# A change to a kernel

A Trainium2 kernel in raw Bass. Each change is traced through the code before it is run; then its result is given, and at the end why.

## The inputs

From the reference program:

~~~python
D_MODEL = 2048
BATCH = 1
SEQ = 256
DEPTH = 1
DEC_BATCH = 8
DEC_SEQ = 4
PAST_LEN = 2048
PAGE_SIZE = 128
N_META = 16
ATTN_WIDTH = D_MODEL // 2
N_HEADS = 8
HEAD_DIM = ATTN_WIDTH // N_HEADS
N_KV_HEADS = 4
ROT_DIM = HEAD_DIM // 4
N_IDX_HEADS = 8
IDX_DIM = 64
IDX_ROT_DIM = IDX_DIM // 4
TOPK_MAX = 256
POOL_WIDTH = D_MODEL - ATTN_WIDTH
POOL_WINDOWS = (2, 4, 8, 16)
POOL_GROUP = POOL_WIDTH // len(POOL_WINDOWS)
POOL_CTX = max(POOL_WINDOWS) - 1
MIX_WIDTH = ATTN_WIDTH + POOL_WIDTH
D_FF = 5632
CONV_WIDTH = 3
ROPE_THETA = 500000.0
Q_BLOCK = 128
LN_EPS = 1e-5
DEEPNORM_ALPHA = (2.0 * DEPTH) ** 0.25
DEEPNORM_BETA = (8.0 * DEPTH) ** -0.25
IN_SIZES = (N_HEADS * HEAD_DIM, N_KV_HEADS * HEAD_DIM, N_KV_HEADS * HEAD_DIM,
            N_IDX_HEADS * IDX_DIM, IDX_DIM, N_IDX_HEADS, POOL_WIDTH)
IN_WIDTH = sum(IN_SIZES)
IN_OFFSETS = tuple(int(o) for o in np.cumsum(IN_SIZES)[:-1])
kernel_name = "hymba_dsa_pool_convffn_deepnorm_step"
~~~

The reference program's inputs, by name, type and shape:

~~~text
x_prompt: float32 [1, 256, 2048]
x_sample: float32 [8, 4, 2048]
cache_k: float32 [1, 160, 128, 4, 128]
cache_v: float32 [1, 160, 128, 4, 128]
cache_idx_k: float32 [1, 160, 128, 64]
state_pool: float32 [1, 8, 15, 1024]
state_conv: float32 [1, 8, 2, 11264]
page_table: int32 [8, 16]
meta_tokens: float32 [16, 2048]
w_in: float32 [1, 2048, 3656]
w_pool: float32 [1, 4, 256, 256]
pool_scale: float32 [1, 1024]
w_out: float32 [1, 2048, 2048]
ln1_g: float32 [1, 2048]
ln1_b: float32 [1, 2048]
w_up: float32 [1, 2048, 11264]
conv_w: float32 [1, 3, 11264]
conv_b: float32 [1, 11264]
w_down: float32 [1, 5632, 2048]
ln2_g: float32 [1, 2048]
ln2_b: float32 [1, 2048]
~~~

## The kernel

This version passes the check below. Parts that the changes do not touch are left out, as marked.

~~~python
import numpy as np
import concourse.bass as bass
from concourse import mybir
from contextlib import ExitStack
D = 2048
META, SEQ, DB, DQ = 16, 256, 8, 4
TP = META + SEQ
TS = DB * DQ
T = TP + TS
NH, KVH, HD = 8, 4, 128
IH, ID = 8, 64
PAST, PAGE = 2048, 128
NPG = PAST // PAGE
NPAGES = DB * NPG
# ... lines 15 to 23 left out
SCALE = HD ** -0.5
NEG = float(np.finfo(np.float32).min)
FAR = 1.0e30
KB = D // 128
# ... lines 28 to 33 left out
IKW = ID + IH
IN0, NIN = IK0 + 2, 6
OUT0, NOUT = IN0 + 8 * NIN, 4
UP0, NUP = OUT0 + 8 * NOUT, DFF // 256
DN0, NDN = UP0 + 8 * NUP, 4
DNC = FB // CK
END = DN0 + DNC * NDN
POOL_LO = (IN0 + 8, OUT0)
LO_GAP = POOL_LO[1] - POOL_LO[0]
# ... lines 43 to 49 stand in the diff
U_EXT = 2 + TP + DB * (2 + DQ) + 4
US0 = 2 + TP
UO = 2 + TP + DB * (2 + DQ) - 2
TOK = ((0, 128), (128, 128), (256, 16), (272, 32))
PQ = ((0, 128, 128, 0), (128, 128, 256, 128), (256, 16, 272, 384))
# ... lines 55 to 62 left out
def back(c):
    return 2 if c < 2 else 3
def loads(n):
# ... lines 66 to 71 stand in the diff
          yT, kT_out, vT_out, ikT_out, pT_out, cT_out):
    f32, f32r, i32 = mybir.dt.float32, mybir.dt.float32r, mybir.dt.int32
    ALU, ACT, AX = mybir.AluOpType, mybir.ActivationFunctionType, mybir.AxisListType
    at = [-(-nc.sbuf_base // 32) * 32]
    def region(size):
        start = at[0]
        at[0] += -(-size // 32) * 32
        return start
    def put(name, shape, dt=f32, where=None):
        if where is None:
            where = region(4 * int(np.prod(shape[1:])))
        return nc.alloc_sbuf_tensor_at(name, shape, dt, offset=where)
# ... lines 84 to 92 stand in the diff
    w_hi = put("w_hi", [128, RING, CK * CW], f32r)
    w_lo = put("w_lo", [128, RING, CK * CW], f32r)
    ident = put("ident", [128, 128])
    ones = put("ones", [128, 128])
# ... lines 97 to 99 left out
    tiny = put("tiny", [128, 16])
    top8 = put("top8", [128, 8])
    pt_sb = put("pt_sb", [1, NPAGES], i32)
    sel_sb = put("sel_sb", [128, 2, TS])
    wsel = put("wsel", [128, 2, TS])
# ... lines 105 to 110 left out
    score = put("score", [TS, PAST + TS], f32, r1)
    work = put("work", [TS, PAST + TS], f32, r1 + 4 * (PAST + TS))
# ... lines 113 to 118 left out
    k_ring = put("k_ring", [128, KR, 512], f32, r2)
    v_ring_k = put("v_ring_k", [128, KR, 512], f32, r2)
    z1 = put("z1", [128, KB, T], f32, r2)
    r3 = region(2 * 8 * T * 4)
    ik_a = put("ik_a", [128, DB, 4, PAGE], f32, r3)
    pooled = put("pooled", [128, 8, T], f32, r3)
    wp_sb = put("wp_sb", [128, 4, 2, 256], f32, r3 + 8 * T * 4)
    a_hi = put("a_hi", [128, 8, T], f32r, r3)
    a_lo = put("a_lo", [128, 8, T], f32r, r3 + 8 * T * 4)
    r4 = region(8 * P_EXT * 4)
    iq_t = put("iq_t", [128, 4, T], f32, r4)
# ... lines 130 to 140 stand in the diff
    v_t = put("v_t", [128, KVH, T], f32, r6)
    prob = put("prob", [128, 3, TP], f32, r6)
    prob_t = put("prob_t", [128, 3, TP], f32, r6 + 3264)
# ... lines 144 to 149 stand in the diff
    p_score = put("p_score", [128, 656])
    assert at[0] <= nc.sbuf_usable_end, at[0]
    at[0] = second
# ... lines 153 to 163 left out
    with ExitStack() as ctx:
        G = ctx.enter_context(nc.psum_tensor("G", [128, 4, 512], f32))
        A = ctx.enter_context(nc.psum_tensor("A", [128, 4, 512], f32))
        def sem(name):
            return ctx.enter_context(nc.semaphore(name))
        raw_in = [sem(f"raw_in{r}") for r in range(RING)]
        consts_in, late_in, pages_in, ctx_in = sem("consts_in"), sem("late_in"), sem("pages_in"), sem("ctx_in")
        ik_in = [sem("ik_in_a"), sem("ik_in_b")]
        k_in = [sem(f"k_in{r}") for r in range(KR)]
        v_in = [sem(f"v_in{r}") for r in range(VR)]
        x_again, pool_in, conv_in = sem("x_again"), sem("pool_in"), sem("conv_in")
        rows_out, v_out = sem("rows_out"), sem("v_out")
        hi_done, lo_dve, lo_pool, chunk_used = sem("hi_done"), sem("lo_dve"), sem("lo_pool"), sem("chunk_used")
        tile_done, g_free = sem("tile_done"), sem("g_free")
        preset = sem("preset")
        ik_proj, ik_kept, ik_roped, ik_twice = sem("ik_proj"), sem("ik_kept"), sem("ik_roped"), sem("ik_twice")
        iq_roped, iq_packed = sem("iq_roped"), sem("iq_packed")
        iw_turned, wtok_kept, wsel_kept = sem("iw_turned"), sem("wtok_kept"), sem("wsel_kept")
        s_raw, s_relu, s_sum, s_kept = sem("s_raw"), sem("s_relu"), sem("s_sum"), sem("s_kept")
        p_raw, p_relu, p_acc, p_causal = sem("p_raw"), sem("p_relu"), sem("p_acc"), sem("p_causal")
        q_roped, k_roped, v_turned, v_kept = sem("q_roped"), sem("k_roped"), sem("v_turned"), sem("v_kept")
        qk_kept, k_used = sem("qk_kept"), sem("k_used")
        new_done, new_kept = sem("new_done"), sem("new_kept")
        windowed, pool_mm, m_high, m_split = sem("windowed"), sem("pool_mm"), sem("m_high"), sem("m_split")
# ... lines 188 to 197 stand in the diff
        ctx_put, tail_put, conv_a, conv_v, silu_done, gated_done = (
            sem("ctx_put"), sem("tail_put"), sem("conv_a"), sem("conv_v"), sem("silu_done"), sem("gated_done"))
        h_high, h_split, residual = sem("h_high"), sem("h_split"), sem("residual")
        dve_own, act_own, pool_own = sem("dve_own"), sem("act_own"), sem("pool_own")
# ... lines 202 to 207 left out
        def wait_used(eng, n):
            if n >= IQ0:
                eng.wait_ge(chunk_used, n + 1 - IQ0)
# ... lines 211 to 218 left out
        def _(sp):
# ... lines 220 to 232 left out
            def page_number(j):
                return sp.value_load(pt_sb[0:1, j:j + 1], min_val=0, max_val=NPHYS - 1)
# ... lines 235 to 253 left out
            def load_k(j):
                if j == 0:
                    sp.wait_ge(s_sum, 10)
                    sp.wait_ge(wsel_kept, 2)
# ... lines 258 to 274 stand in the diff
                sp.dma_start(dst, v_cache[bass.ds(r, 1)].rearrange("a p n -> p (a n)")).then_inc(v_in[slot], 16)
            for n in range(IN0 + 8, IN0 + 18):
                load_chunk(n, w_in[(n - IN0) // 8, :, (n - IN0) % 8])
# ... lines 278 to 281 left out
            for j in range(KR):
                load_k(j)
            for s in range(2, 6):
# ... lines 285 to 289 left out
                for j in range(KR + 32 * (s - 2), min(KR + 32 * (s - 1), NPAGES)):
                    load_k(j)
            sp.wait_ge(k_roped, 4)
            sp.dma_start(kT_out, k_t[:]).then_inc(rows_out, 16)
            sp.wait_ge(g_free, 4 * 5)
            sp.dma_start(vT_out, v_t[:]).then_inc(v_out, 16)
            sp.dma_start(wp_sb[:], w_pool).then_inc(pool_in, 16)
            sp.wait_ge(g_free, 4 * 7)
            sp.dma_start(pT_out, p_ext[:, :, P_OUT:P_EXT]).then_inc(rows_out, 16)
# ... lines 299 to 305 stand in the diff
            def steady(i, first, c, src):
                sp.wait_ge(lo_dve, i * 8 + (first + c - back(c) + 1 - LO_GAP))
                sp.dma_start(raw[:, c % RING, :], src).then_inc(raw_in[c % RING], 16)
            with sp.Fori(1, NOUT) as i:
                for c in range(8):
                    steady(i, OUT0, c, w_out[bass.ds(i, 1), :, c].rearrange("a p n -> p (a n)"))
# ... lines 312 to 334 left out
        def _(pe):
# ... lines 336 to 339 left out
            def chunk(c, rhs, k0, blocks, tile_free=None):
                for j in range(4):
                    if tile_free is not None:
                        tile_free(j)
                    for k in range(CK):
# ... lines 345 to 347 left out
                        mm = three(G[:, j, 0:T], hi, lo, xh, xl, k0 + k == 0, k0 + k == blocks - 1)
# ... lines 349 to 359 left out
            for c in range(2):
                wait_lo(pe, IK0 + c)
                for k in range(8):
                    hi, lo = w_hi[:, c, IKW * k:IKW * k + IKW], w_lo[:, c, IKW * k:IKW * k + IKW]
                    mm = three(A[0:IKW, 0, 0:T], hi, lo, *x_parts(8 * c + k), c + k == 0, c == 1 and k == 7)
# ... lines 365 to 373 left out
            def score_sum(e, c):
# ... lines 375 to 378 left out
                for g in range(2):
                    mm = pe.matmul(G[0:TS, c, :], wsel[:, g, :], relu_s[:, e % 2, g, :],
# ... lines 381 to 383 left out
            for e, c in enumerate(rounds):
# ... lines 385 to 391 left out
                for g in range(2):
                    for m in range(4):
                        b = 4 * g + m
                        mm = pe.matmul(A[32 * m:32 * m + 32, 2 * (e % 2) + g, :],
# ... lines 396 to 398 left out
                    mm.then_inc(s_raw, 1)
# ... lines 400 to 402 left out
            for g in range(2):
                for m in range(4):
                    b = 4 * g + m
                    mm = pe.matmul(A[32 * m:32 * m + 32, 0, 32 * g:32 * g + 32],
                                   iq_s[0:64, DQ * b:DQ * b + DQ, :], ik_d[0:64, TP:T], start=True, stop=True)
            mm.then_inc(s_raw, 1)
# ... lines 409 to 411 left out
            for g in range(2):
                mm = pe.matmul(G[0:TS, 0, 0:TS], wsel[:, g, :], relu_s[:, 0, g, 0:TS], start=g == 0, stop=g == 1)
                mm.then_inc(s_sum, 1)
            pe.wait_ge(iq_roped, 4)
            for u in range(24):
# ... lines 417 to 422 left out
                o = 64 * (h % 2)
                pe.matmul(A[0:n, u % 4, 0:keys], iq_t[o:o + 64, h // 2, t0:t0 + n], ik_d[o:o + 64, 0:keys],
# ... lines 425 to 452 stand in the diff
            slab(5, IN0 + 32)
            pe.wait_ge(new_kept, 1)
            for a, (t0, n) in enumerate(TOK):
                if a >= 2:
                    pe.wait_ge(v_kept, a - 1)
                for h in range(KVH):
                    mm = pe.transpose(A[0:n, 2 + a % 2, 128 * h:128 * h + 128], v_t[:, h, t0:t0 + n], ident[:])
                mm.then_inc(v_turned, 1)
            sample_scores(4)
            sample_scores(5)
            slab(6, IN0 + 40)
            sample_scores(6)
# ... lines 465 to 471 stand in the diff
                a = 2 * (n % 2)
                for i, out in enumerate((A[:, a, 0:128], A[:, a + 1, 0:256], A[0:16, a, 128:400])):
                    t0, rows, keys, _ = PQ[i]
                    pe.matmul(out, q_t[:, n, t0:t0 + rows], k_t[:, n // 2, 0:keys],
                              start=True, stop=True).then_inc(pa_s, 1)
            def prompt_apply(n):
                for i in range(3):
                    t0, rows, keys, _ = PQ[i]
# ... lines 480 to 482 left out
                    for kt in range(i + 1):
                        kn = min(128, keys - 128 * kt)
                        out = G[0:kn, kt, t0:t0 + rows] if kt < 2 else G[0:kn, 1, 400:400 + rows]
                        mm = pe.transpose(out, prob[0:rows, i, 128 * kt:128 * kt + kn], ident[0:rows, 0:rows])
                    mm.then_inc(pa_t, 1)
# ... lines 488 to 491 left out
                h = 128 * (n // 2)
                pe.matmul(out, v_tok[:, 0, h:h + 128], prob_t[:, 0, :], start=True, stop=False)
# ... lines 494 to 504 stand in the diff
                if g == 0:
                    pe.wait_ge(g_free, 4 * 7)
                if g >= 2:
                    pe.wait_ge(m_split, 2 * g - 2)
                for e in range(2):
                    for c in range(2):
# ... lines 511 to 551 stand in the diff
            pe.wait_ge(sa_lo, 1)
            pe.wait_ge(m_split, 8)
            with pe.Fori(0, NOUT) as i:
                for c in range(8):
                    pe.wait_ge(lo_dve, i * 8 + (OUT0 + c + 1 - LO_GAP))
                    free = (lambda j: pe.wait_ge(g_free, i * 4 + (4 * (SLAB_OUT - 1) + j + 1))) if c == 0 else None
                    chunk(c, mix_parts, CK * c, KB, free)
            def norm(z, tmp, done, round_):
                for k in range(KB):
                    pe.wait_ge(g_free, done + k + 1)
                    mm = pe.matmul(A[:, 1, 0:T], ones[:], z[:, k, :], start=k == 0, stop=k == KB - 1)
                mm.then_inc(mean_mm, 1)
                for k in range(KB):
                    pe.wait_ge(squared, KB * round_ + k + 1)
                    mm = pe.matmul(A[:, 2, 0:T], ones[:], tmp[:, 2 + k % 2, :], start=k == 0, stop=k == KB - 1)
                    mm.then_inc(var_mm, 1)
# ... lines 568 to 588 left out
        def _(pool):
            pool.memset(ones[:], 1.0).then_inc(preset, 1)
            pool.memset(tiny[:, 15:16], EPS).then_inc(preset, 1)
            for i, (t0, n, keys, col) in enumerate(PQ):
                pool.wait_ge(p_acc, 8 * i + 8)
# ... lines 594 to 601 stand in the diff
                pool.tensor_tensor(w_lo[:, c], raw[:, c], w_hi[:, c].bitcast(f32), ALU.subtract).then_inc(lo_pool, 1)
            pool.wait_ge(x1_lo, KB)
            pool.wait_ge(rows_out, 48)
            pool.wait_ge(v_out, 16)
            pool.memset(u_ext[:], 0.0).then_inc(preset, 1)
            pool.wait_ge(preset, 4)
# ... lines 608 to 628 left out
        def _(act):
# ... lines 630 to 674 left out
            act.activation(wtok[:, 0:2].rearrange("p a h -> p (a h)"), A[:, 1, 0:16], ACT.Copy,
                           scale=w_scale).then_inc(wtok_kept, 1)
            act.activation(wtok[0:16, 2], A[0:16, 1, 16:24], ACT.Copy, scale=w_scale).then_inc(wtok_kept, 1)
            for e in range(4):
                for g in range(2):
                    act.wait_ge(s_raw, 2 * e + g + 1)
                    if e >= 2:
                        act.wait_ge(s_sum, 2 * e - 2)
                    act.activation(relu_s[:, e % 2, g, :], A[:, 2 * (e % 2) + g, :], ACT.Relu).then_inc(s_relu, 1)
            act.wait_ge(s_raw, 9)
# ... lines 685 to 687 left out
            for u in range(24):
# ... lines 689 to 692 left out
                act.activation(relu_p[0:n, u % 4, 0:keys], A[0:n, u % 4, 0:keys], ACT.Relu).then_inc(p_relu, 1)
# ... lines 694 to 696 left out
                hi(n)
                hi(n + 1)
# ... lines 699 to 706 stand in the diff
                hi(IN0 + 16 + c)
            next_two(IN0 + 24)
            for j in range(4):
                wait_tile(act, 3, j)
                act.activation(k_t[:, j], G[:, j, 0:T], ACT.Copy).then_inc(g_free, 1)
# ... lines 712 to 717 left out
            act.wait_ge(q_roped, NH)
            for j in range(4):
# ... lines 720 to 733 stand in the diff
            for c in range(3, 8):
                hi(IN0 + 32 + c)
            next_two(IN0 + 40)
            def keep_p(s, m0):
                for j in range(4):
# ... lines 739 to 741 left out
                    act.activation(p_ext[:, m0 + j, CTX:CTX + TP], G[:, j, 0:TP], ACT.Copy).then_inc(act_own, 1)
                    act.activation(samples(p_ext[:, m0 + j, PS0:P_EXT], CTX + DQ, CTX, DQ),
                                   G[:, j, TP:T].rearrange("p (b q) -> p b q", q=DQ), ACT.Copy).then_inc(g_free, 1)
            keep_p(5, 0)
            for a, (t0, n) in enumerate(TOK):
                act.wait_ge(v_turned, a + 1)
                act.activation(v_tok[0:n, a, :], A[0:n, 2 + a % 2, :], ACT.Copy).then_inc(v_kept, 1)
# ... lines 749 to 753 left out
            next_two(OUT0)
            keep_p(6, 4)
            keep_scores(6)
# ... lines 757 to 766 stand in the diff
                    act.activation(prob[0:rows, i, 0:keys], prob[0:rows, i, 0:keys], ACT.Exp,
                                   bias=tiny[0:rows, 3 + i:4 + i], scale=SCALE,
                                   accum_out=tiny[0:rows, 6 + i:7 + i]).then_inc(pa_e, 1)
                if n:
                    act.wait_ge(pa_o, n)
                act.wait_ge(pa_t, 3 * n + 3)
                for i in range(3):
                    if i == 0:
                        act.activation(prob_t[:, 0, 0:128], G[:, 0, 0:128], ACT.Copy).then_inc(pa_tk, 1)
                    elif i == 1:
                        act.activation(prob_t[:, 0:2, 128:256], G[:, 0:2, 128:256], ACT.Copy).then_inc(pa_tk, 1)
                    else:
                        act.activation(prob_t[:, 0:2, 256:TP], G[:, 0:2, 256:TP], ACT.Copy).then_inc(act_own, 1)
# ... lines 780 to 792 stand in the diff
                par = (ln1_sb, ln2_sb)[round_]
                for k in range(KB):
# ... lines 795 to 799 left out
                act.activation(tmp[:, 1], A[:, 2, 0:T], ACT.Sqrt, bias=tiny[:, 15:16],
                               scale=1.0 / D).then_inc(sd_done, 1)
                for k in range(KB):
                    act.wait_ge(scaled, KB * round_ + k + 1)
                    act.activation(z[:, k], z[:, k], ACT.Identity, scale=par[:, 0, k:k + 1],
                                   bias=par[:, 1, k:k + 1]).then_inc(normed, 1)
                    if split:
                        act.wait_ge(normed, KB * round_ + k + 1)
                        act.activation(x_hi[:, k], z[:, k], ACT.Copy).then_inc(x1_hi, 1)
# ... lines 809 to 813 left out
            act.wait_ge(preset, 4)
            with act.Fori(0, NUP) as i:
# ... lines 816 to 827 left out
                for n in range(UP0 + 10, UP0 + 14):
                    for j in {UP0 + 10: (0, 1), UP0 + 11: (2, 3)}.get(n, ()):
# ... lines 830 to 835 left out
                        act.activation(conv[:, j, 0:UO], u_ext[:, j, 0:UO], ACT.Identity,
                                       scale=cp_sb[:, t, 0:1].rearrange("p a w -> p (a w)"),
                                       bias=cp_sb[:, t, 3:4].rearrange("p a w -> p (a w)")).then_inc(conv_a, 1)
# ... lines 839 to 853 left out
        def _(dve):
            own = [0]
            def then(ins):
                own[0] += 1
                ins.then_inc(dve_own, 1)
                dve.wait_ge(dve_own, own[0])
# ... lines 860 to 902 left out
            for u in range(24):
                i, h = u // IH, u % IH
                _, n, keys, col = PQ[i]
                view, part, w = p_score[0:n, col:col + keys], relu_p[0:n, u % 4, 0:keys], wtok[0:n, i, h:h + 1]
# ... lines 907 to 924 left out
            def top_mask(src, buf, k, step):
# ... lines 926 to 931 left out
                for n, o in enumerate(range(0, width, step)):
# ... lines 933 to 935 left out
                    then(dve.tensor_tensor_scan(cs, src[:, o:o + m], src[:, o:o + m], start, ALU.add, ALU.max))
                    then(dve.scalar_tensor_tensor(out=src[:, o:o + m], in0=cs, scalar=c[:, 1:2], in1=src[:, o:o + m],
                                                  op0=ALU.is_le, op1=ALU.mult))
            dve.wait_ge(iq_roped, 4)
            rope_heads(q_t, range(4), q_roped, 4)
            for i, (_, n, keys, col) in enumerate(PQ):
                dve.wait_ge(p_causal, i + 1)
                dve.wait_ge(q_roped, 4)
                src, buf = p_score[0:n, col:col + keys], p_work[0:n, col:col + keys]
                last = TOPK_P // 8 - 1
                top_rounds(src, buf, range(last + 1), 0, last)
                top_mask(src, buf, TOPK_P, keys)
# ... lines 948 to 953 stand in the diff
            dve.wait_ge(q_roped, NH)
            rope_heads(k_t, range(4), k_roped, 12)
            top_rounds(score[:], work[:], range(4, 16), 0, last)
            def windows(m):
# ... lines 958 to 961 left out
                for lv in range(m // 2 + 1):
                    s, b = 2 ** lv, 2 ** (lv + 1) - 1
                    then(dve.tensor_tensor(win[:, lv % 2, b:P_EXT], a[:, b:P_EXT], a[:, b - s:P_EXT - s], ALU.add))
# ... lines 965 to 967 left out
                then(dve.scalar_tensor_tensor(out=pooled[:, m, 16:TP], in0=a[:, CTX + 16:CTX + TP], scalar=1.0 / w,
                                              in1=x[:, CTX + 16:CTX + TP], op0=ALU.mult, op1=ALU.subtract))
                then(dve.tensor_tensor(pooled[:, m, 0:16], o, x[:, CTX:CTX + 16], ALU.subtract))
                dve.scalar_tensor_tensor(out=pooled[:, m, TP:T].rearrange("p (b q) -> p b q", q=DQ),
                                         in0=samples(a[:, PS0:P_EXT], CTX + DQ, CTX, DQ), scalar=1.0 / w,
                                         in1=samples(x[:, PS0:P_EXT], CTX + DQ, CTX, DQ),
                                         op0=ALU.mult, op1=ALU.subtract).then_inc(windowed, 1)
                dve.wait_ge(windowed, m + 1)
            dve.wait_ge(late_in, 64)
            dve.wait_ge(k_roped, KVH)
            for m in range(4):
# ... lines 979 to 998 stand in the diff
                a = 2 * (n % 2)
                banks = (A[:, a, 0:128], A[:, a + 1, 0:256], A[0:16, a, 128:400])
                dve.wait_ge(pa_s, 3 * n + 3)
                for i, (t0, rows, keys, col) in enumerate(PQ):
                    if n:
                        dve.wait_ge(pa_t, 3 * (n - 1) + i + 1)
                    then(dve.tensor_tensor_reduce(prob[0:rows, i, 0:keys], banks[i], p_score[0:rows, col:col + keys],
                                                  1.0, NEG, ALU.add, ALU.max, tiny[0:rows, i:i + 1]))
                    dve.tensor_scalar(tiny[0:rows, 3 + i:4 + i], tiny[0:rows, i:i + 1], -SCALE, None,
                                      ALU.mult).then_inc(pa_m, 1)
                for i, (t0, rows, keys, col) in enumerate(PQ):
                    dve.wait_ge(pa_e, 3 * n + i + 1)
                    then(dve.reciprocal(tiny[0:rows, 9 + i:10 + i], tiny[0:rows, 6 + i:7 + i]))
                    dve.tensor_scalar(prob[0:rows, i, 0:keys], prob[0:rows, i, 0:keys], tiny[0:rows, 9 + i:10 + i],
                                      None, ALU.mult).then_inc(pa_n, 1)
                if n:
                    dve.wait_ge(pa_hi, n)
                    dve.tensor_tensor(a_lo[:, n - 1, 0:TP], G[:, 2 + (n - 1) % 2, 0:TP],
                                      a_hi[:, n - 1, 0:TP].bitcast(f32), ALU.subtract).then_inc(pa_lo, 1)
# ... lines 1018 to 1058 stand in the diff
            dve.wait_ge(x_again, 16)
            for s in range(NOUT):
                for n in range(OUT0 + 8 * s + 8, OUT0 + 8 * s + 10):
                    lo(n)
                for j in range(4):
                    wait_tile(dve, SLAB_OUT + s, j)
                    k = 4 * s + j
                    dve.scalar_tensor_tensor(out=z1[:, k], in0=z1[:, k], scalar=ALPHA, in1=G[:, j, 0:T],
                                             op0=ALU.mult, op1=ALU.add).then_inc(g_free, 1)
                for n in range(OUT0 + 8 * s + 10, OUT0 + 8 * s + (16 if s < 3 else 11)):
                    lo(n)
            def norm(z, tmp, round_, split):
                dve.wait_ge(mean_mm, round_ + 1)
                then(dve.tensor_scalar(tmp[:, 0], A[:, 1, 0:T], 1.0 / D, None, ALU.mult))
                for k in range(KB):
                    dve.tensor_tensor(z[:, k], z[:, k], tmp[:, 0], ALU.subtract).then_inc(centred, 1)
# ... lines 1075 to 1077 left out
                for k in range(KB + 1):
                    if k < KB:
                        dve.tensor_tensor(z[:, k], z[:, k], tmp[:, 0], ALU.mult).then_inc(scaled, 1)
# ... lines 1081 to 1142 left out
def constants():
    f = np.float32
    ident = np.eye(128, dtype=f)
# ... lines 1146 to 1167 left out
def kernel(x_prompt, x_sample, cache_k, cache_v, cache_idx_k, state_pool, state_conv, page_table,
# ... lines 1169 to 1188 left out
    ident, e8, sel, new, rope, count = constants()
    ins = dict(
# ... lines 1191 to 1214 left out
    def rows(t):
# ... lines 1216 to 1225 left out
~~~

## The check

Each version is built for the chip and then run in the instruction-level simulator with its race detector on. The run must end, and the outputs must be finite and agree with the reference within bounds. A version can fail by a data race, a semaphore race, a deadlock, NaN or inf, wrong values, a read of memory that it has not written, or a refusal by the build. The simulator fills memory that was never written with NaN and refuses most reads of bytes that still belong to an earlier tile.

## Change 1, to the kernel above

~~~diff
--- before.py
+++ after.py
@@ -43,7 +43,8 @@
 SLAB_OUT, SLAB_UP = 1 + NIN, 1 + NIN + NOUT
 SLAB_DN = SLAB_UP + NUP
 KR = 8
-VX, VR = 17, 25
+VX, VR = 10, 18
+NSTEP, UNIT = 8, 4
 P_EXT = CTX + TP + DB * (CTX + DQ)
 PS0 = CTX + TP
 P_OUT = PS0 - CTX
@@ -66,6 +67,9 @@
     return sum(1 for m in range(n + 1) if position(m) % RING == position(n) % RING)
 def per_slab(c):
     return sum(1 for k in range(8) if k % RING == c % RING)
+def key_page(j):
+    step, b, i = j // 16, j // UNIT % 4, j % UNIT
+    return NPG * (4 * (step // 4) + b) + 4 * (step % 4) + i
 def layer(nc, xT, w_iq, w_ik, w_in, w_out, w_up, w_down, kT_cache, v_cache, ik_cache, pages,
           pool_ctx, conv_ctx, w_pool, pool_scale, ln1, ln2, conv_p,
           ident_c, e8_c, sel_c, new_c, rope_c, count_c,
@@ -84,9 +88,9 @@
     xr = region(2 * KB * T * 4)
     x_hi = put("x_hi", [128, KB, T], f32r, xr)
     x_lo = put("x_lo", [128, KB, T], f32r, xr + KB * T * 4)
-    v_ring_x = put("v_ring_x", [128, VX, 512], f32, xr)
-    mask_s = put("mask_s", [128, NPG + 1, TS], f32, xr + VX * 2048)
-    smax = put("smax", [128, DB * 32], f32, xr + VX * 2048 + 2176)
+    p_tok = put("p_tok", [128, 2, 4, NPG, 32], f32, xr)
+    p_new = put("p_new", [128, 2, 128], f32, xr + 2 * NPG * 512)
+    v_ring_x = put("v_ring_x", [128, VX, 512], f32, xr + 2 * NPG * 512 + 1024)
     raw_at = region(RING * CK * CW * 4)
     raw = put("raw", [128, RING, CK * CW], f32, raw_at)
     ln_b = put("ln_b", [128, 4, 304], f32, raw_at)
@@ -130,11 +134,18 @@
     iq_s = put("iq_s", [128, TS, IH], f32, r4 + 4864)
     relu_p = put("relu_p", [128, 4, TP], f32, r4 + 4864 + 1024)
     p_ext = put("p_ext", [128, 8, P_EXT], f32, r4)
-    r5 = region(DB * 544 * 4)
+    r5 = region(2 * (PAST + TS) * 4)
     ik_b = put("ik_b", [128, DB, 4, PAGE], f32, r5)
-    s_buf = put("s_buf", [128, DB, 544], f32, r5)
+    s_all = put("s_all", [128, 2, PAST + TS], f32, r5)
     ln_a = put("ln_a", [128, 4, T], f32, r5)
-    q_t = put("q_t", [128, NH, T])
+    r8 = region(NH * T * 4)
+    q_t = put("q_t", [128, NH, T], f32, r8)
+    o_sb = put("o_sb", [128, 2, 512], f32, r8)
+    o_new = put("o_new", [128, 2, 512], f32, r8 + 4096)
+    o_mix = put("o_mix", [128, 2, 128], f32, r8 + 8192)
+    q_pad = put("q_pad", [128, DB, NH, 16])
+    q_new = put("q_new", [128, 2, NH, 16])
+    stat = put("stat", [128, 18])
     k_t = put("k_t", [128, KVH, T])
     r6 = region(2 * 3264)
     p_work = put("p_work", [128, 656], f32, r6)
@@ -144,6 +155,8 @@
     v_tok = put("v_tok", [128, 4, 512])
     r7 = region(2 * P_EXT * 4)
     win = put("win", [128, 2, P_EXT], f32, r7)
+    spread = put("spread", [TS, 2, 128], f32, r7)
+    pick = put("pick", [128, KVH, 44], f32, r7 + 1024)
     swap = put("swap", [128, T], f32, r7)
     ik_d = put("ik_d", [128, T])
     rope_q = put("rope_q", [32, 2, T])
@@ -188,10 +201,12 @@
         p_masked, s_masked = sem("p_masked"), sem("s_masked")
         pa_s, pa_m, pa_e, pa_n = sem("pa_s"), sem("pa_m"), sem("pa_e"), sem("pa_n")
         pa_t, pa_tk, pa_o, pa_hi, pa_lo = sem("pa_t"), sem("pa_tk"), sem("pa_o"), sem("pa_hi"), sem("pa_lo")
-        mask_t, mask_kept = sem("mask_t"), sem("mask_kept")
-        max_col, max_t, max_diag, max_all = sem("max_col"), sem("max_t"), sem("max_diag"), sem("max_all")
-        s_shift, s_exp, s_colsum, s_den = sem("s_shift"), sem("s_exp"), sem("s_colsum"), sem("s_den")
-        v_used, sa_o, sa_n, sa_hi, sa_lo = sem("v_used"), sem("sa_o"), sem("sa_n"), sem("sa_hi"), sem("sa_lo")
+        q_padded, mask_rep, mask_added = sem("q_padded"), sem("mask_rep"), sem("mask_added")
+        s_top, s_exp, s_rsum, picked = sem("s_top"), sem("s_exp"), sem("s_rsum"), sem("picked")
+        pt_t, pt_act, pt_dve = sem("pt_t"), sem("pt_act"), sem("pt_dve")
+        pn_t, pn_kept, on_done, on_kept = sem("pn_t"), sem("pn_kept"), sem("on_done"), sem("on_kept")
+        v_used, o_kept, o_read, mix_kept = sem("v_used"), sem("o_kept"), sem("o_read"), sem("mix_kept")
+        sa_t, sa_hi, sa_lo = sem("sa_t"), sem("sa_hi"), sem("sa_lo")
         mean_mm, centred, squared, var_mm = sem("mean_mm"), sem("centred"), sem("squared"), sem("var_mm")
         sd_done, rstd_done, scaled, normed, x1_hi, x1_lo = (
             sem("sd_done"), sem("rstd_done"), sem("scaled"), sem("normed"), sem("x1_hi"), sem("x1_lo"))
@@ -258,17 +273,17 @@
                     sp.wait_ge(iq_roped, 4)
                     sp.wait_ge(ik_roped, 1)
                 if j >= KR:
-                    sp.wait_ge(k_used, j - KR + 1)
-                r = page_number(j)
+                    sp.wait_ge(k_used, (j - KR) // UNIT + 1)
+                r = page_number(key_page(j))
                 sp.dma_start(k_ring[:, j % KR, :],
                              kT_cache[bass.ds(r, 1)].rearrange("a p n -> p (a n)")).then_inc(k_in[j % KR], 16)
             def load_v(j):
                 if j == 0:
                     wait_used(sp, OUT0 - 1)
                 if j == VX:
-                    sp.wait_ge(k_used, NPAGES)
+                    sp.wait_ge(k_used, NPAGES // UNIT)
                 if j >= VR:
-                    sp.wait_ge(v_used, j - VR + 1)
+                    sp.wait_ge(v_used, (j - VR) // UNIT + 1)
                 slot = j % VR
                 dst = v_ring_x[:, slot, :] if slot < VX else v_ring_k[:, slot - VX, :]
                 r = page_number(j)
@@ -299,7 +314,7 @@
             load_chunk(OUT0 + 2, w_out[0, :, 2])
             for j in range(NPAGES):
                 load_v(j)
-            sp.wait_ge(v_used, NPAGES)
+            sp.wait_ge(v_used, NPAGES // UNIT)
             sp.dma_start(z1[:], xT.rearrange("p (k t) -> p k t", t=T)).then_inc(x_again, 16)
             for c in range(3, 8):
                 load_chunk(OUT0 + c, w_out[0, :, c])
@@ -425,28 +440,31 @@
                           start=True, stop=True).then_inc(p_raw, 1)
             pe.wait_ge(s_kept, 5)
             slab(2, IN0 + 8)
-            def sample_scores(b):
-                if b == 0:
-                    pe.wait_ge(q_roped, NH)
+            def sample_scores(step):
+                if step == 0:
+                    pe.wait_ge(q_padded, DB + 1)
                     pe.wait_ge(p_relu, 24)
-                if b >= 2:
-                    pe.wait_ge(qk_kept, b - 1)
-                for g in range(NPG):
-                    j = NPG * b + g
-                    pe.wait_ge(k_in[j % KR], 16 * (j // KR + 1))
+                if step >= 2:
+                    pe.wait_ge(qk_kept, step - 1)
+                for u in range(4):
+                    b, slot = 4 * (step // 4) + u, UNIT * u % KR
+                    for i in range(UNIT):
+                        pe.wait_ge(k_in[slot + i], 16 * ((16 * step + UNIT * u) // KR + 1))
                     for h in range(KVH):
-                        mm = pe.matmul(A[:, b % 2, 32 * g + 8 * h:32 * g + 8 * h + 8],
-                                       k_ring[:, j % KR, 128 * h:128 * h + 128],
-                                       q_t[:, 2 * h:2 * h + 2, TP + DQ * b:TP + DQ * b + DQ], start=True, stop=True)
+                        mm = pe.matmul(A[32 * h:32 * h + 32, step % 2, :], q_pad[:, b, 2 * h:2 * h + 2, :],
+                                       k_ring[:, slot:slot + UNIT, 128 * h:128 * h + 128],
+                                       start=u == 0, stop=u == 3)
                     mm.then_inc(k_used, 1)
             slab(3, IN0 + 16)
             sample_scores(0)
             sample_scores(1)
             slab(4, IN0 + 24)
             pe.wait_ge(k_roped, KVH)
-            for h in range(KVH):
-                mm = pe.matmul(A[0:TS, 2, 64 * h:64 * h + 64], k_t[:, h, TP:T], q_t[:, 2 * h:2 * h + 2, TP:T],
-                               start=True, stop=True)
+            for g in range(2):
+                for h in range(KVH):
+                    mm = pe.matmul(A[32 * h:32 * h + 32, 2, TS * g:TS * g + TS],
+                                   q_new[:, g, 2 * h:2 * h + 2, :], k_t[:, h, TP:T],
+                                   start=True, stop=True)
             mm.then_inc(new_done, 1)
             sample_scores(2)
             sample_scores(3)
@@ -465,7 +483,9 @@
             sample_scores(7)
             def prompt_scores(n):
                 if n == 0:
-                    pe.wait_ge(mask_kept, 3)
+                    pe.wait_ge(pn_kept, 1)
+                    pe.wait_ge(pt_act, 4)
+                    pe.wait_ge(pt_dve, 4)
                     pe.wait_ge(v_kept, 4)
                 if n >= 2:
                     pe.wait_ge(pa_m, 3 * (n - 1))
@@ -494,11 +514,18 @@
                 pe.matmul(out[:, 128:TP], v_tok[:, 1, h:h + 128], prob_t[:, 1, 128:TP], start=False, stop=False)
                 pe.matmul(out[:, 256:TP], v_tok[0:16, 2, h:h + 128], prob_t[0:16, 2, 256:TP],
                           start=False, stop=True).then_inc(pa_o, 1)
-            pe.wait_ge(qk_kept, DB)
+            pe.wait_ge(qk_kept, NSTEP)
             pe.wait_ge(s_masked, 1)
-            for g in range(NPG):
-                pe.transpose(A[:, 0, TS * g:TS * g + TS], score[:, PAGE * g:PAGE * g + PAGE], ident[0:TS, 0:TS])
-            pe.transpose(A[0:TS, 1, 0:TS], score[:, PAST:PAST + TS], ident[0:TS, 0:TS]).then_inc(mask_t, 1)
+            pe.wait_ge(new_kept, 1)
+            for k in range(NSTEP):
+                if k >= 2:
+                    pe.wait_ge(mask_added, k - 1)
+                pe.matmul(A[:, k % 2, :], spread[:, k // 4, :], score[:, 512 * (k % 4):512 * (k % 4) + 512],
+                          start=True, stop=True).then_inc(mask_rep, 1)
+            for g in range(2):
+                mm = pe.matmul(A[:, 2, TS * g:TS * g + TS], spread[:, g, :], score[:, PAST:PAST + TS],
+                               start=True, stop=True)
+            mm.then_inc(mask_rep, 1)
             pe.wait_ge(pool_in, 16)
             for g in range(4):
                 pe.wait_ge(windowed, 2 * g + 2)
@@ -511,41 +538,67 @@
                         mm = pe.matmul(G[:, 2 * (g % 2) + e, 0:T], wp_sb[:, g, c, 128 * e:128 * e + 128],
                                        pooled[:, 2 * g + c, :], start=c == 0, stop=c == 1)
                     mm.then_inc(pool_mm, 1)
+            for k in range(NSTEP):
+                g = k // 4
+                pe.wait_ge(s_exp, g + 1)
+                if k == 0:
+                    pe.wait_ge(mask_added, NSTEP)
+                if k >= 2:
+                    pe.wait_ge((pt_act, pt_dve)[k % 2], k // 2)
+                for i in range(4):
+                    o = 512 * (k % 4) + 128 * i
+                    mm = pe.transpose(A[:, k % 2, 128 * i:128 * i + 128], s_all[:, g, o:o + 128], ident[:])
+                mm.then_inc(pt_t, 1)
+            for g in range(2):
+                mm = pe.transpose(A[0:TS, 2, 128 * g:128 * g + 128], s_all[:, g, PAST:PAST + TS], ident[:])
+            mm.then_inc(pn_t, 1)
             pe.wait_ge(m_split, 8)
             for n in range(NH + 1):
                 if n < NH:
                     prompt_scores(n)
                 if n:
                     prompt_apply(n - 1)
-            pe.wait_ge(max_col, DB)
             pe.wait_ge(pa_m, 3 * NH)
-            pe.wait_ge(preset, 1)
-            for a in range(2):
-                mm = pe.transpose(A[:, 2, 128 * a:128 * a + 128], smax[:, 128 * a:128 * a + 128], ident[:])
-            mm.then_inc(max_t, 1)
-            pe.wait_ge(max_diag, 2)
-            for a in range(2):
-                mm = pe.matmul(A[:, 3, 128 * a:128 * a + 128], ones[:], prob_t[:, a, 0:128], start=True, stop=True)
-            mm.then_inc(max_all, 1)
-            pe.wait_ge(mask_kept, 3)
-            for b in range(DB):
-                pe.wait_ge(s_exp, b + 1)
+            for g in range(2):
+                if g:
+                    pe.wait_ge(on_kept, 1)
+                pe.matmul(A[:, 3, :], p_new[0:TS, g, :], v_tok[0:TS, 3, :], start=True, stop=True).then_inc(on_done, 1)
+            def sample_apply(b):
+                if b >= 2:
+                    pe.wait_ge(o_kept, b - 1)
+                for u in range(4):
+                    for i in range(UNIT):
+                        j = NPG * b + UNIT * u + i
+                        slot = j % VR
+                        pe.wait_ge(v_in[slot], 16 * (j // VR + 1))
+                        page = v_ring_x[:, slot, :] if slot < VX else v_ring_k[:, slot - VX, :]
+                        mm = pe.matmul(A[32 * i:32 * i + 32, b % 2, :], p_tok[:, b // 4, b % 4, UNIT * u + i, :], page,
+                                       start=u == 0, stop=u == 3)
+                    mm.then_inc(v_used, 1)
+            def sample_gather(b):
+                g, o = b // 4, 12 - 4 * (b % 4)
+                pe.wait_ge(o_kept, b + 1)
+                if b == 0:
+                    pe.wait_ge(picked, 1)
+                    pe.wait_ge(on_kept, 2)
                 for h in range(KVH):
-                    pe.matmul(A[:, 0, 32 * b + 8 * h:32 * b + 8 * h + 8], v_tok[0:TS, 3, 128 * h:128 * h + 128],
-                              s_buf[0:TS, b, 512 + 8 * h:520 + 8 * h], start=h == 0, stop=False,
-                              skip_group_check=True)
-                for g in range(NPG):
-                    j = NPG * b + g
-                    slot = j % VR
-                    pe.wait_ge(v_in[slot], 16 * (j // VR + 1))
-                    page = v_ring_x[:, slot, :] if slot < VX else v_ring_k[:, slot - VX, :]
+                    mm = pe.matmul(A[32 * h:32 * h + 32, 2, 128 * g:128 * g + 128], pick[:, h, o:o + 32],
+                                   o_sb[:, b % 2, 128 * h:128 * h + 128], start=b % 4 == 0, stop=False)
+                mm.then_inc(o_read, 1)
+                if b % 4 == 3:
                     for h in range(KVH):
-                        mm = pe.matmul(A[:, 0, 32 * b + 8 * h:32 * b + 8 * h + 8], page[:, 128 * h:128 * h + 128],
-                                       s_buf[:, b, 32 * g + 8 * h:32 * g + 8 * h + 8],
-                                       start=False, stop=g == NPG - 1, skip_group_check=True)
-                    mm.then_inc(v_used, 1)
-            pe.wait_ge(s_colsum, DB)
-            pe.matmul(A[:, 3, 256:512], ones[:], smax[:], start=True, stop=True).then_inc(s_den, 1)
+                        mm = pe.matmul(A[32 * h:32 * h + 32, 2, 128 * g:128 * g + 128], ident[:, 32 * h:32 * h + 32],
+                                       o_new[:, g, 128 * h:128 * h + 128], start=False, stop=True)
+                    mm.then_inc(o_read, 1)
+            for b in range(DB + 1):
+                if b < DB:
+                    sample_apply(b)
+                if b:
+                    sample_gather(b - 1)
+            for g in range(2):
+                pe.wait_ge(mix_kept, g + 1)
+                mm = pe.transpose(A[:, 3, 128 * g:128 * g + 128], o_mix[:, g, :], ident[:])
+            mm.then_inc(sa_t, 1)
             def mix_parts(k):
                 return (a_hi[:, k], a_lo[:, k]) if k < 8 else (m_hi[:, k - 8], m_lo[:, k - 8])
             pe.wait_ge(pa_lo, NH)
@@ -594,8 +647,7 @@
                 view = p_score[0:n, col:col + keys]
                 pool.affine_select(out=view, in_=view, pattern=[[-1, keys]], compare_op=ALU.is_ge, fill=NEG,
                                    base=t0, channel_multiplier=1).then_inc(p_causal, 1)
-            pool.wait_ge(s_raw, 8)
-            pool.memset(s_buf[:, :, 512:544], 0.0).then_inc(preset, 1)
+            pool.memset(q_pad[:], 0.0).then_inc(preset, 1)
             for n in range(*POOL_LO):
                 pool.wait_ge(hi_done, n + 1)
                 c = position(n) % RING
@@ -699,8 +751,9 @@
             def keep_scores(b):
                 if b == 0:
                     act.wait_ge(s_relu, 9)
-                act.wait_ge(k_used, NPG * (b + 1))
-                act.activation(s_buf[:, b, 0:512], A[:, b % 2, :], ACT.Copy).then_inc(qk_kept, 1)
+                act.wait_ge(k_used, 4 * (b + 1))
+                act.activation(s_all[:, b // 4, 512 * (b % 4):512 * (b % 4) + 512], A[:, b % 2, :],
+                               ACT.Copy).then_inc(qk_kept, 1)
             next_two(IN0 + 16)
             keep_q(2)
             for c in range(2, 8):
@@ -720,14 +773,8 @@
                 wait_tile(act, 4, j)
                 act.activation(v_t[:, j], G[:, j, 0:T], ACT.Copy).then_inc(g_free, 1)
             act.wait_ge(new_done, 1)
-            act.wait_ge(preset, 3)
-            for h in range(KVH):
-                for r in range(2):
-                    o = 512 + 8 * h + 4 * r
-                    ins = act.activation(s_buf[0:TS, :, o:o + 4],
-                                         A[0:TS, 2, 64 * h + 32 * r:64 * h + 32 * r + 32]
-                                         .rearrange("p (b q) -> p b q", q=DQ), ACT.Copy)
-            ins.then_inc(new_kept, 1)
+            act.activation(s_all[:, :, PAST:PAST + TS], A[:, 2, 0:2 * TS].rearrange("p (g t) -> p g t", g=2),
+                           ACT.Copy).then_inc(new_kept, 1)
             keep_scores(2)
             hi(IN0 + 34)
             keep_scores(3)
@@ -757,10 +804,21 @@
             hi(OUT0 + 2)
             keep_scores(7)
             act.wait_ge(late_in, 64)
-            act.wait_ge(mask_t, 1)
+            act.wait_ge(mask_rep, NSTEP + 1)
             for m in range(8):
                 act.wait_ge(pool_mm, m + 1)
                 act.activation(m_hi[:, m], G[:, m % 4, 0:T], ACT.Copy, scale=psc[:, m:m + 1]).then_inc(m_high, 1)
+            for g in range(2):
+                act.wait_ge(s_top, 1)
+                act.activation(s_all[:, g, :], s_all[:, g, :], ACT.Exp, bias=stat[:, 12 + g:13 + g], scale=SCALE,
+                               accum_out=stat[:, 14 + g:15 + g]).then_inc(s_exp, 1)
+            for k in range(0, NSTEP, 2):
+                act.wait_ge(pt_t, k + 1)
+                act.activation(p_tok[:, k // 4, :, k % 4 * 4:k % 4 * 4 + 4].rearrange("p b g (m q) -> p b (g m) q", q=DQ),
+                               A[:, k % 2, :].rearrange("p (x b q) -> p b x q", b=4, q=DQ),
+                               ACT.Copy).then_inc(pt_act, 1)
+            act.wait_ge(pn_t, 1)
+            act.activation(p_new[0:TS].rearrange("p g t -> p (g t)"), A[0:TS, 2, 0:256], ACT.Copy).then_inc(pn_kept, 1)
             for n in range(NH):
                 for i, (t0, rows, keys, _) in enumerate(PQ):
                     act.wait_ge(pa_m, 3 * n + i + 1)
@@ -780,13 +838,24 @@
                         act.activation(prob_t[0:16, 2, 256:TP], G[0:16, 1, 400:416], ACT.Copy).then_inc(pa_tk, 1)
                 act.wait_ge(pa_o, n + 1)
                 act.activation(a_hi[:, n, 0:TP], G[:, 2 + n % 2, 0:TP], ACT.Copy).then_inc(pa_hi, 1)
+            for g in range(2):
+                act.wait_ge(on_done, g + 1)
+                act.activation(o_new[:, g, :], A[:, 3, :], ACT.Copy).then_inc(on_kept, 1)
+            act.wait_ge(s_rsum, 1)
             for b in range(DB):
-                act.wait_ge(s_shift, b + 1)
-                act.activation(s_buf[:, b], s_buf[:, b], ACT.Exp, scale=SCALE).then_inc(s_exp, 1)
-            act.wait_ge(sa_n, 1)
-            act.activation(a_hi[:, :, TP:T].rearrange("p m (b q) -> p m b q", q=DQ),
-                           win[:, 1, 0:256].rearrange("p (b m q) -> p m b q", m=NH, q=DQ),
-                           ACT.Copy).then_inc(sa_hi, 1)
+                act.wait_ge(v_used, 4 * (b + 1))
+                if b >= 2:
+                    act.wait_ge(o_read, b - 1 + (b - 2) // 4)
+                act.activation(o_sb[:, b % 2, :], A[:, b % 2, :], ACT.Copy).then_inc(o_kept, 1)
+                if b % 4 == 0 and b:
+                    act.wait_ge(o_read, 5 * (b // 4))
+                    act.activation(o_mix[:, b // 4 - 1, :], A[:, 2, 128 * (b // 4 - 1):128 * (b // 4)], ACT.Copy,
+                                   scale=stat[:, 15 + b // 4:16 + b // 4]).then_inc(mix_kept, 1)
+            act.wait_ge(o_read, 10)
+            act.activation(o_mix[:, 1, :], A[:, 2, 128:256], ACT.Copy, scale=stat[:, 17:18]).then_inc(mix_kept, 1)
+            act.wait_ge(sa_t, 1)
+            act.activation(a_hi[:, :, TP:T].rearrange("p m (g c) -> p g m c", g=2),
+                           A[:, 3, 0:256].rearrange("p (g m c) -> p g m c", g=2, m=NH), ACT.Copy).then_inc(sa_hi, 1)
             for n in range(OUT0 + 3, UP0 + RING):
                 hi(n)
             def norm(z, tmp, round_, split):
@@ -948,6 +1017,13 @@
                 then(dve.tensor_tensor(src, src, buf, ALU.add))
                 then(dve.tensor_scalar(src, src, FAR, -FAR, ALU.mult, ALU.add))
             rope_heads(q_t, range(4, 8), q_roped, 4)
+            dve.wait_ge(q_roped, NH)
+            dve.wait_ge(preset, 3)
+            dve.tensor_copy(q_new[:], q_t[:, :, TP:T].rearrange("p m (g c) -> p g m c", g=2)).then_inc(q_padded, 1)
+            for b in range(DB):
+                o = 4 * (b % 4)
+                dve.tensor_copy(q_pad[:, b, :, o:o + 4],
+                                q_t[:, :, TP + DQ * b:TP + DQ * b + DQ]).then_inc(q_padded, 1)
             last = TOPK_S // 8 - 1
             dve.wait_ge(s_kept, 5)
             top_rounds(score[:], work[:], range(0, 4), 0, last)
@@ -979,20 +1055,44 @@
                 windows(m)
             top_rounds(score[:], work[:], range(16, last + 1), 0, last)
             top_mask(score[:], work[:], TOPK_S, 416)
-            dve.tensor_tensor(score[:], score[:], work[:], ALU.add).then_inc(s_masked, 1)
+            then(dve.tensor_tensor(score[:], score[:], work[:], ALU.add))
+            then(dve.tensor_scalar(score[:], score[:], FAR, -FAR, ALU.mult, ALU.add))
             for m in range(4, 8):
                 windows(m)
-            dve.wait_ge(mask_t, 1)
-            wait_used(dve, OUT0 - 1)
-            dve.memset(mask_s[:, NPG], -FAR).then_inc(mask_kept, 1)
-            dve.tensor_scalar(mask_s[:, 0:NPG].rearrange("p g t -> p (g t)"), A[:, 0, :], FAR, -FAR,
-                              ALU.mult, ALU.add).then_inc(mask_kept, 1)
-            dve.wait_ge(mask_kept, 2)
-            dve.tensor_scalar(mask_s[0:TS, NPG], A[0:TS, 1, 0:TS], FAR, -FAR, ALU.mult, ALU.add).then_inc(mask_kept, 1)
+            for g in range(2):
+                then(dve.tensor_copy(spread[:, g, :].rearrange("p (m c) -> p m c", c=16),
+                                     ident[0:TS, 16 * g:16 * g + 16].unsqueeze(1).to_broadcast([TS, NH, 16])))
+            then(dve.memset(pick[:], 0.0))
+            for r in range(2):
+                then(dve.tensor_reduce(pick[:, :, 12 + 16 * r:16 + 16 * r],
+                                       ident[:].rearrange("p (j h r q) -> p r h q j", j=4, h=KVH, r=2)[:, r],
+                                       AX.X, ALU.add))
+            dve.nop().then_inc(s_masked, 1)
+            dve.nop().then_inc(picked, 1)
+            for k in range(NSTEP):
+                dve.wait_ge(mask_rep, k + 1)
+                g, o = k // 4, 512 * (k % 4)
+                part = s_all[:, g, o:o + 512]
+                dve.tensor_tensor_reduce(part, A[:, k % 2, :], part, 1.0, NEG, ALU.add, ALU.max,
+                                         stat[:, 5 * g + k % 4:5 * g + k % 4 + 1]).then_inc(mask_added, 1)
+            dve.wait_ge(mask_rep, NSTEP + 1)
+            for g in range(2):
+                part = s_all[:, g, PAST:PAST + TS]
+                then(dve.tensor_tensor_reduce(part, A[:, 2, TS * g:TS * g + TS], part, 1.0, NEG, ALU.add, ALU.max,
+                                              stat[:, 5 * g + 4:5 * g + 5]))
+            dve.wait_ge(mask_added, NSTEP)
+            then(dve.tensor_reduce(stat[:, 10:12], stat[:, 0:10].rearrange("p (g c) -> p g c", g=2), AX.X, ALU.max))
+            dve.tensor_scalar(stat[:, 12:14], stat[:, 10:12], -SCALE, None, ALU.mult).then_inc(s_top, 1)
             for m in range(8):
                 dve.wait_ge(m_high, m + 1)
                 dve.scalar_tensor_tensor(out=m_lo[:, m], in0=G[:, m % 4, 0:T], scalar=psc[:, m:m + 1],
                                          in1=m_hi[:, m].bitcast(f32), op0=ALU.mult, op1=ALU.subtract).then_inc(m_split, 1)
+            for k in range(1, NSTEP, 2):
+                dve.wait_ge(pt_t, k + 1)
+                dve.tensor_copy(p_tok[:, k // 4, :, k % 4 * 4:k % 4 * 4 + 4].rearrange("p b g (m q) -> p b (g m) q", q=DQ),
+                                A[:, k % 2, :].rearrange("p (x b q) -> p b x q", b=4, q=DQ)).then_inc(pt_dve, 1)
+            dve.wait_ge(s_exp, 2)
+            dve.reciprocal(stat[:, 16:18], stat[:, 14:16]).then_inc(s_rsum, 1)
             dve.wait_ge(v_out, 16)
             dve.wait_ge(v_turned, 4)
             for n in range(NH):
@@ -1018,41 +1118,12 @@
             dve.wait_ge(pa_hi, NH)
             dve.tensor_tensor(a_lo[:, NH - 1, 0:TP], G[:, 2 + (NH - 1) % 2, 0:TP],
                               a_hi[:, NH - 1, 0:TP].bitcast(f32), ALU.subtract).then_inc(pa_lo, 1)
-            dve.wait_ge(new_kept, 1)
-            dve.wait_ge(qk_kept, DB)
-            dve.wait_ge(mask_kept, 3)
-            for b in range(DB):
-                rows = s_buf[:, b].rearrange("p (g m q) -> p g m q", m=NH, q=DQ)
-                far = mask_s[:, :, DQ * b:DQ * b + DQ].unsqueeze(2).to_broadcast([128, NPG + 1, NH, DQ])
-                then(dve.tensor_tensor(rows, rows, far, ALU.add))
-                dve.tensor_reduce(smax[:, 32 * b:32 * b + 32], s_buf[:, b].rearrange("p (g c) -> p c g", c=32),
-                                  AX.X, ALU.max).then_inc(max_col, 1)
-            dve.wait_ge(max_t, 1)
-            dve.wait_ge(pa_o, NH)
-            for a in range(2):
-                then(dve.tensor_reduce(tiny[:, 12 + a:13 + a], A[:, 2, 128 * a:128 * a + 128], AX.X, ALU.max))
-                dve.tensor_scalar(prob_t[:, a, 0:128], ident[:], tiny[:, 12 + a:13 + a], None,
-                                  ALU.mult).then_inc(max_diag, 1)
-            dve.wait_ge(max_all, 1)
-            for b in range(DB):
-                rows = s_buf[:, b].rearrange("p (g c) -> p g c", c=32)
-                top = A[:, 3, 32 * b:32 * b + 32].unsqueeze(1).to_broadcast([128, NPG + 1, 32])
-                dve.tensor_tensor(rows, rows, top, ALU.subtract).then_inc(s_shift, 1)
-            for b in range(DB):
-                dve.wait_ge(s_exp, b + 1)
-                dve.tensor_reduce(smax[:, 32 * b:32 * b + 32], s_buf[:, b].rearrange("p (g c) -> p c g", c=32),
-                                  AX.X, ALU.add).then_inc(s_colsum, 1)
             for n in range(OUT0, OUT0 + 3):
                 lo(n)
-            dve.wait_ge(s_den, 1)
-            then(dve.reciprocal(win[:, 0, 0:256], A[:, 3, 256:512]))
-            dve.wait_ge(v_used, NPAGES)
-            dve.tensor_tensor(win[:, 1, 0:256], A[:, 0, 0:256], win[:, 0, 0:256], ALU.mult).then_inc(sa_n, 1)
             dve.wait_ge(sa_hi, 1)
-            dve.wait_ge(sa_n, 1)
-            dve.tensor_tensor(a_lo[:, :, TP:T].rearrange("p m (b q) -> p m b q", q=DQ),
-                              win[:, 1, 0:256].rearrange("p (b m q) -> p m b q", m=NH, q=DQ),
-                              a_hi[:, :, TP:T].rearrange("p m (b q) -> p m b q", q=DQ).bitcast(f32),
+            dve.tensor_tensor(a_lo[:, :, TP:T].rearrange("p m (g c) -> p g m c", g=2),
+                              A[:, 3, 0:256].rearrange("p (g m c) -> p g m c", g=2, m=NH),
+                              a_hi[:, :, TP:T].rearrange("p m (g c) -> p g m c", g=2).bitcast(f32),
                               ALU.subtract).then_inc(sa_lo, 1)
             for n in range(OUT0 + 3, OUT0 + 8):
                 lo(n)
~~~

### Trace

1. Hunks in order.
- `VX, VR = 10, 18`; new `NSTEP, UNIT = 8, 4`; `key_page(j)` reorders K pages.
- `xr` now holds `p_tok`, `p_new`, `v_ring_x`.
- `s_all` in `r5`; `o_sb`, `o_new`, `o_mix` alias `q_t`; new `q_pad`, `q_new`, `stat`.
- `spread`, `pick` alias `win` and `swap` in `r7`.
- New semaphores; SP counts `k_used`, `v_used` per 4 pages.
- PE: `sample_scores` into A banks 0/1; new keys into bank 2; mask matmuls with `spread`; transposes; `sample_apply`, `sample_gather`, `sa_t`.
- Pool: memset of `q_pad` replaces that of `s_buf`; `pool.wait_ge(s_raw, 8)` goes.
- ACT: copies to `s_all`, Exp, `p_tok`, `p_new`, `o_new`, `o_sb`, `o_mix`, `a_hi`.
- DVE: `q_new`, `q_pad`, `spread`, `pick`, two `nop` increments, masking, `stat`, `p_tok`; `wait_used(dve, OUT0 - 1)` goes with the old mask block.

2. Space. T = 304, so `xr` is 2·16·304·4 = 38912 B. `p_tok` 2·4·16·32·4 = 16384, `p_new` 1024, ring 10·2048 = 20480: 37888 fits. `r8` is 9728 B; `o_mix` ends at 9216. `pick` ends at 1024 + 704 = 1728, below 2·P_EXT·4. Net growth: 4096 + 1024 + 96 (`stat`, rounded) − (17408 − 16640) = 4448 B against `assert at[0] <= nc.sbuf_usable_end`; the total depends on lines left out.

3. K ring. `sample_scores(0)`: u = 0 uses slots 0–3 and waits 16; u = 2 uses slots 0–3 and waits 16·(8//8 + 1) = 32. Step 7, u = 3: slots 4–7, 16·(124//8 + 1) = 256, the 16th load. SP j = 8 waits `k_used` 1, j = 127 waits 119//4 + 1 = 30, the unit that read j = 116..119 in those slots. `key_page(127)` = 16·(4 + 3) + 12 + 3 = 127; `key_page(20)` = 16·1 + 4 + 0 = 20; `key_page(16)` = 4, batch 0 page 4, which step 1, u = 0 expects. Counts agree.

4. Score accumulation. Each h writes partitions 32h..32h+31, with `start=u == 0`. The Trainium skill, "PSUM — Partial Sum Buffer", says a first matmul clears bits only in the quadrants it writes, so the four groups stay apart. `q_pad` is zero outside columns 4(b%4)..+4, so the four batches add into distinct rows. The memset is pool's third `preset` increment; DVE waits `preset, 3` before its copies, and PE waits `q_padded, DB + 1` = 9. `keep_scores(b)` waits 4(b+1) and PE reuses the bank after `qk_kept, step - 1`.

5. Removed `pool.wait_ge(s_raw, 8)`: it guarded `r5` against `ik_b` readers. The memset now targets its own region. ACT's first write to `r5` follows `act.wait_ge(s_relu, 9)`, later than `s_raw` 8, which closes it.

6. Who orders `spread` against `win`? `windows(7)` ends with `dve.wait_ge(windowed, m + 1)` before the `spread` copies. Those copies, the `pick` memset and both reduces go through `then`, which waits on `dve_own` after each. Is `dve.nop().then_inc(s_masked, 1)` a valid signal? The same PSUM page warns that an increment on a trailing nop fires once earlier work is dispatched, not completed. Here the nop stands behind an explicit wait for the last reduce's completion, so nothing is in flight. The score scaling is also a `then`. The signal is sound, and `picked` likewise.

7. Mask phase. PE waits `qk_kept, 8`, `s_masked`, `new_kept`; banks 0/1 alternate under `mask_added, k - 1`. Bank 2 was last read by ACT's `v_tok` copy at a = 2; ACT's `keep_scores(7)` comes later in its queue and `qk_kept` 8 follows it. DVE reads bank 2 after `mask_rep, 9`. `stat[:, 0:10]` is reduced after `mask_added, 8` and the two `then` steps. Each `tensor_tensor_reduce` has one PSUM input.

8. Transposes. k = 0 waits `s_exp` 1 and `mask_added` 8. k = 2 waits `pt_act` 1, k = 3 `pt_dve` 1, k = 7 `pt_dve` 3. ACT reads bank 0 only, DVE bank 1 only. The `pn_t` write to bank 2 follows `s_exp` 2, hence `s_top`, hence DVE's bank 2 reads. Deadlock? ACT's Exp follows `m_hi` 0..7, which need `pool_mm` for g ≥ 2, which need `m_split`; DVE reaches `m_lo` after `s_top` with no wait on `s_exp` before it. The chain resolves.

9. `p_tok` overwrites `x_hi`, and DVE lost `wait_used`. Both writers wait `pt_t`, a PE increment issued after `slab(6, IN0 + 40)`, the last `w_in` slab; matmuls complete in program order. The `p_tok` view groups `(g m)` over strides 32 and 4·8, contiguous, giving [4,32,4] on both sides. Indices: column x·16 + b·4 + q with x = 8i + m matches.

10. V ring. `v_ring_x` starts at 17408, past `p_new`. Unit u of batch b reads j = 16b + 4u + i. j = 18 (slot 0) waits `v_used` 1; j = 19 waits 1; j = 22 waits 4//4 + 1 = 2, covering page 4. Circular? Unit 4 holds j = 16..19, and 18, 19 need only unit 0. j = 127 waits 109//4 + 1 = 28, while its unit is number 32. No cycle.

11. `o_new`, `o_sb` over `q_t`. The last reader is `prompt_scores(7)`; `on_done` comes later on PE. Bank 3 is written after `pa_m, 24`, and again after `on_kept, 1`. `sample_apply(0)` writes bank 0 after that same wait.

12. Bank 2 between gather and `o_mix`. PE order: apply(4), gather(3) (`o_read` 4, 5), apply(5), gather(4). ACT at b = 4 increments `o_kept` to 5, then waits `o_read, 5` and reads `A[:, 2, 0:128]`, all 128 partitions, incrementing `mix_kept`. PE's `sample_gather(4)` waits only `pe.wait_ge(o_kept, b + 1)` = 5 and writes `A[32h.., 2, 128:256]`. Does apply(5) in front help? It waits `o_kept` 4 and `v_in`; loads j = 80..95 wait `v_used` at most 77//4 + 1 = 20, a PE count. No wait on `mix_kept` precedes gather(4); the first is before the `sa_t` transposes. So a PE write and an ACT read of bank 2, same quadrants, are unordered. The PSUM page states that disjoint columns of one bank and quadrant still collide. gather(5) is safe: `o_kept` 6 is behind the read in ACT's queue. The bytes are disjoint, so values stay right in a simulator that checks by address.

13. `o_sb` reuse: b = 2 waits `o_read` 1; b = 6 waits 5 + 1 = 6, gather(4); b = 5 waits 4, gather(3)'s first. Correct. At the end ACT reads bank 3 for `a_hi` and DVE follows on `sa_hi`.

14. Weighing. The space assertion of step 2 would fire first but cannot be summed. The counts, aliases and nop signals close. The one fault the printed lines show is step 12: bank 2 written by gather(4) with nothing ordering it against ACT's `o_mix` read, a missing edge present on every schedule. The forecast is a reported PSUM bank conflict; a pass remains possible if only overlapping bytes count.

Verdict before the run: it fails with a data race (chance of passing: 30 in 100).

### Result

The version failed with a data race.

~~~text
PsumBankConflict: PSUM bank conflict (core 0): PE WRITE(A) and the earlier Activation READ(A) both use PSUM bank 6, partitions 0-31, and nothing orders them: the earlier instruction is Activation instruction #247 and engine PE is only synchronized with Activation instructions through #246.
Prior Instruction I-11310 : ACT Activation wait:S[o_read]>=5 out=[dt.float32@o_mix_97_set:[[256, 128], [1, 128]]] in=[dt.float32@A_set+1024:[[2048, 128], [1, 128]], 0, dt.float32@stat_100_set+16:[[18, 128], [1, 1]], 0] func=ActivationFunctionType.Copy  update:S[mix_kept]++1
Current Instruction I-8647 :  PE Matmult wait:S[o_kept]>=5 out=[dt.float32@A_set+1152:[[2048, 32], [1, 128]]] in=[dt.float32@o_sb_95_set:[[1024, 128], [1, 128]], dt.float32@pick_109_set+12:[[176, 128], [1, 32]]] start_tensor_calc=True stop_tensor_calc=False tile_size=(128, 32) tile_position=(0, 0) 
~~~

## Trying a fix

Step 12 found this fault. ACT's `o_mix` copy, instruction #247, reads `A_set+1024` after `o_read` 5. PE's gather(4) writes `A_set+1152` after `o_kept` 5, which reaches only #246. Both are in bank 6; PE lacks a wait for `mix_kept` 1.

~~~diff
--- before.py
+++ after.py
@@ -582,4 +582,6 @@
                     pe.wait_ge(picked, 1)
                     pe.wait_ge(on_kept, 2)
+                if b == 4:
+                    pe.wait_ge(mix_kept, 1)
                 for h in range(KVH):
                     mm = pe.matmul(A[32 * h:32 * h + 32, 2, 128 * g:128 * g + 128], pick[:, h, o:o + 32],
~~~

The first `mix_kept` increment completes ACT's read before gather(4) writes bank 2. It needs `o_read` 5, already issued by gather(3), so no cycle forms. The second increment needs `o_read` 10, which comes only after gather(7), so the new wait has no semaphore race. No space is added. Gathers 5 to 7 follow in PE order, and the final transposes keep their waits. The remaining risk is a later fault that the conflict hid, such as wrong values in the tail. Chance of passing: 85 in 100.

The patched version passed the check.

The pass confirms that `mix_kept` 1 supplies the missing edge; the patched version was not run on a chip. The wait covers the one gather that could meet the read. Moving ACT's `if b % 4 == 0 and b:` block above the `o_sb` copy would also make PE's wait for `o_kept` 5 cover the read: gather(3), which raises `o_read` to 5, needs only `o_kept` 4. That placement was not run.

## Why change 1 failed

The rule is in the Trainium skill, "PSUM — Partial Sum Buffer": software must keep two engines apart by bank and 32-partition quadrant, not by address. Before the change, the sample sums had one reader, DVE, and its `dve.wait_ge(v_used, NPAGES)` stood behind the last page's matmuls, so no later group was written beside that read.

On a chip (not run), an overlap raises `PSUM_COLLISION`, status 1004, and can corrupt `o_mix`; from ACT, `sample_apply(5)` needs only `o_kept` 4, so both accesses can start together.

The trace in hindsight. Step 12 decided it, with the right pair, counts and rule. The result settles two doubts of step 14: the space assertion of step 2, whose total rested on left-out lines, did not fire, and the checker reports two engines in one bank and the same partitions even where their bytes are disjoint. Step 5 rested on left-out lines for the ninth `s_relu` increment. The patched version passed with the lines of steps 3 to 11 unchanged and only one wait added to those of step 12.

To carry over. When a change packs two matmul results into different columns of one PSUM bank in the same 32-partition quadrants, and another engine may still read the first, check that the wait before the second group's first matmul counts, directly or through another wait, that read or a compute instruction or drain queued after it on the reading engine, not only one queued before it.
